# A change to a kernel

A Trainium2 kernel in Tile. Each change is traced through the code before it is run; then its result is given, and at the end why.

## The inputs

From the reference program:

~~~python
D_MODEL = 2048
BATCH = 1
SEQ = 512
DEPTH = 1
DEC_BATCH = 8
DEC_SEQ = 16
PAST_LEN = 512
CHUNK = 64
N_META = 16
MIX_WIDTH = D_MODEL
DN_WIDTH = MIX_WIDTH // 2
DN_HEAD_DIM = 128
DN_HEADS = DN_WIDTH // DN_HEAD_DIM
QKV_DIM = 3 * DN_WIDTH
CONV_W = 4
S5_WIDTH = MIX_WIDTH - DN_WIDTH
S5_GROUP_CH = 16
S5_GROUPS = S5_WIDTH // S5_GROUP_CH
S5_STATE = 64
IN_PROJ_DIM = QKV_DIM + DN_WIDTH + 2 * DN_HEADS + S5_WIDTH
FFN_HIDDEN = ((8 * D_MODEL // 3 + 255) // 256) * 256
DEEPNORM_ALPHA = (2.0 * DEPTH) ** 0.25
DEEPNORM_BETA = (8.0 * DEPTH) ** -0.25
LN_EPS = 1e-5
RMS_EPS = 1e-6
kernel_name = 'hybrid_gdn_s5_streaming_encoder'
_first_inputs = setup_inputs
_narrow_inputs = setup_inputs
~~~

The reference program's inputs, by name, type and shape:

~~~text
x_prompt: float32 [1, 512, 2048]
x_sample: float32 [8, 16, 2048]
state_conv_qkv: float32 [1, 8, 3, 3072]
state_delta: float32 [1, 8, 8, 128, 128]
state_s5_re: float32 [1, 8, 64, 64]
state_s5_im: float32 [1, 8, 64, 64]
meta_tokens: float32 [16, 2048]
ln_in_g: float32 [2048]
ln_in_b: float32 [2048]
w_in: float32 [1, 2048, 5136]
conv_w: float32 [1, 4, 3072]
dn_a_log: float32 [1, 8]
dn_dt_bias: float32 [1, 8]
dn_norm_w: float32 [1, 128]
s5_a_re: float32 [1, 64, 64]
s5_a_im: float32 [1, 64, 64]
s5_log_dt: float32 [1, 64]
s5_b_re: float32 [1, 64, 64, 16]
s5_b_im: float32 [1, 64, 64, 16]
s5_c_re: float32 [1, 64, 16, 64]
s5_c_im: float32 [1, 64, 16, 64]
s5_d: float32 [1, 1024]
s5_w_glu: float32 [1, 1024, 1024]
s5_b_glu: float32 [1, 1024]
w_out: float32 [1, 2048, 2048]
ln1_g: float32 [1, 2048]
ln1_b: float32 [1, 2048]
ffn_w_gate: float32 [1, 2048, 5632]
ffn_w_up: float32 [1, 2048, 5632]
ffn_w_down: float32 [1, 5632, 2048]
ln2_g: float32 [1, 2048]
ln2_b: float32 [1, 2048]
~~~

## The kernel

This version passes the check below. Parts that the changes do not touch are left out, as marked.

~~~python
from collections import deque
import math
from itertools import chain, cycle
from contextlib import nullcontext, ExitStack, contextmanager
import numpy as np
import concourse.bass as bass
import concourse.tile as tile
from concourse import mybir
F32 = mybir.dt.float32
F32R = mybir.dt.float32r
I32 = mybir.dt.int32
AF = mybir.ActivationFunctionType
ALU = mybir.AluOpType
ENGINES = tuple(getattr(mybir.EngineType, x) for x in ("PE", "Activation", "DVE", "Pool", "SP"))
PSUM = bass.MemoryType.PSUM
DRAM = bass.MemoryType.DRAM
P = 128
D = 2048
KT = D // P
NMETA, NPR, NSB, NSL = 16, 512, 8, 16
TP = NMETA + NPR
T = TP + NSB * NSL
# ... lines 23 to 25 left out
COL_Z, COL_A, COL_U = 3072, 4096, 4112
# ... lines 27 to 30 left out
UNITS = [(0, 112), (112, 112), (224, 112), (336, 96), (432, 96), (528, 128)]
# ... lines 32 to 35 left out
NCH = TO // 4
UORDER = (4, 5, 6, 7, 0, 1, 2, 3)
HT = TO // 2
# ... lines 39 to 42 left out
CUT = 16 + 2 * P
# ... lines 44 to 47 left out
FLAT = T * 129
TWO_PI = 2.0 * math.pi
CONST = {}
def _consts():
# ... lines 52 to 54 left out
    parts = {}
# ... lines 56 to 67 left out
    parts["cidx"] = np.tile(cidx[None, :], (P, 1))
    parts["sel32"] = (row % 32) == np.arange(32)[None, :]
    parts["dmask"] = parts["cidx"] > 0
    at, arrs = 0, []
# ... lines 72 to 79 left out
class Builder:
    def __init__(self, tc, io, stop=None):
        self.tc, self.nc, self.io, self.stop = tc, tc.nc, io, stop
# ... lines 83 to 90 left out
    def rsqrt(self, pool, x, shape, tag):
# ... lines 92 to 96 left out
        yf = yi.bitcast(F32)
        v.tensor_scalar(yi, x.bitcast(I32), -0.5, float(0x5F3759DF), op0=ALU.mult, op1=ALU.add)
        for _ in range(3):
# ... lines 100 to 103 left out
    def exp(self, pool, out, x, shape, tag):
# ... lines 105 to 111 left out
        hi, lo = 0.693359375, -2.12194440e-4
# ... lines 113 to 122 left out
    def push(self, src, kn, n):
        def load():
            raw = self.wp.tile([P, 1024], F32, name="raw", tag="raw", bufs=2)[:, : kn * n]
# ... lines 126 to 128 left out
    def halves(self, val, n):
        nc = self.nc
        w = val.shape[1]
        hi = self.wp.tile([P, 1024], F32R, name="whi", tag="whi", bufs=3)[:, :w]
        lo = self.wp.tile([P, 1024], F32R, name="wlo", tag="wlo", bufs=3)[:, :w]
# ... lines 134 to 140 left out
    def advance(self, ahead):
        while self.units and len(self.issued) < ahead:
            if not self.loaded:
                self.loaded.append(self.units[0][0]())
            self.issued.append(self.units.pop(0)[1](self.loaded.pop(0)))
        if self.units and not self.loaded:
            self.loaded.append(self.units[0][0]())
# ... lines 148 to 150 left out
    def push_quad(self, blocks, kn, n):
        names = ("11", "12", "21", "22")
        for nm in names:
            self.quads.append((blocks[int(nm[1]) - 1][int(nm[0]) - 1], kn, n))
        at = len(self.quads) - 4
        st = {}
        def raw(nm):
# ... lines 158 to 160 left out
        def total(key, x, y, op):
            o = self.wp.tile([P, 1024], F32, name="raw", tag="raw", bufs=2)[:, : kn * n]
            self.nc.vector.tensor_tensor(o, x, y, op=op)
            st[key] = o
            return o
        def make(key):
            if key == "S1":
                v = total("S1", raw("21"), raw("22"), ALU.add)
            elif key == "S2":
                v = total("S2", st["S1"], raw("11"), ALU.subtract)
            elif key == "S4":
                v = total("S4", raw("12"), st["S2"], ALU.subtract)
            elif key == "S3":
                v = total("S3", raw("11"), raw("21"), ALU.subtract)
            else:
                v = raw(key)
            return self.halves(v, n)
        return lambda key: self.units.append((lambda: None, lambda _: make(key)))
    def load_quads(self, upto):
        while len(self.raws) <= min(upto, len(self.quads) - 1):
            src, kn, n = self.quads[len(self.raws)]
            r = self.rawp.tile([P, 1024], F32, name="rq", tag="rq", bufs=self.nrq)[:, : kn * n]
            self.nc.sync.dma_start(r.rearrange("p (k n) -> p k n", n=n), src)
            self.raws.append(r)
    def build(self):
        tc, nc, io = self.tc, self.nc, self.io
        with ExitStack() as ctx:
            self.dr = ctx.enter_context(tc.tile_pool(name="dr", bufs=1, space=DRAM))
# ... lines 189 to 195 left out
            self.scr_kq = [self.dr.tile([P, 2, T], F32, name=f"scr_kq{h}") for h in range(PRE)]
            self.scr_v = [self.dr.tile([P, T], F32, name=f"scr_v{h}") for h in range(PRE)]
            self.scr_g = [self.dr.tile([FLAT], F32, name=f"scr_g{i}") for i in range(2)]
            self.scr_r = [self.dr.tile([2, FLAT], F32, name=f"scr_r{i}") for i in range(2)]
# ... lines 200 to 205 left out
            self.par = ctx.enter_context(tc.tile_pool(name="par", bufs=1, reuse_waits="tile"))
            self.wp = ctx.enter_context(tc.tile_pool(name="wp", bufs=1, reuse_waits="tile"))
# ... lines 208 to 218 left out
    def c(self, name, n=None, m=None):
        at, w = CONST[name]
        if name == "ident":
            return self.ident[: (n or P), : (m or P)]
        return self.consts[: (n or P), at - P : at - P + (m or w)]
    def queue_units(self):
        w = self.io["w_in"][0].rearrange("(k p) n -> p k n", p=P)
# ... lines 226 to 252 left out
        for j in range(22):
            for src in (wg, wu):
                self.sets.append(([[src[kh][:, :, 256 * j + P * mh : 256 * j + P * mh + P] for mh in range(2)] for kh in range(2)], 8, P))
        for j0, jn in ROUNDS:
            for q in range(4):
                self.sets.append(([[wd[kh][:, j0 : j0 + jn, 512 * q + 256 * mh : 512 * q + 256 * mh + 256] for mh in range(2)]
                                   for kh in range(2)], jn, 256))
        for i, (blocks, kn, n) in enumerate(self.sets):
# ... lines 261 to 268 left out
        for _ in LAST:
            for d in range(8):
                self.push(tail[:, :, 256 * d : 256 * d + 256], 4, 256)
    def phase_a(self):
        tc, nc, io = self.tc, self.nc, self.io
        with ExitStack() as ctx:
# ... lines 275 to 279 left out
            part = lambda pool, c, i: pool.tile([P, 8, T], F32R, name=f"h{c}{i}")
            hh = self.hx.enter_context(tc.tile_pool(name="hh0", bufs=1, reuse_waits="tile"))
            self.h_hi, self.h_lo = ([part(hh, c, 0)] for c in "hl")
            self.hx1 = ExitStack()
            hh = self.hx1.enter_context(tc.tile_pool(name="hh1", bufs=1, reuse_waits="tile"))
            self.h_hi.append(part(hh, "h", 1))
            self.h_lo.append(part(hh, "l", 1))
            cut = lambda x: x.rearrange("p k n -> p (k n)")[:, : 8 * TO].rearrange("p (k n) -> p k n", n=TO)
            self.gel = [cut(x[0]) for x in (self.h_hi, self.h_lo)]
# ... lines 289 to 291 left out
            with tc.tile_pool(name="s5", bufs=1, side="right", reuse_waits="tile") as self.s5p:
                with tc.tile_pool(name="boot", bufs=1, side="right", reuse_waits="tile") as bp:
                    self.boot(bp)
                with tc.tile_pool(name="s5u", bufs=1, side="right", reuse_waits="tile") as self.s5u:
# ... lines 296 to 298 left out
            with tc.tile_pool(name="dl", bufs=1, side="right", reuse_waits="tile") as self.dl:
                self.heads_phase()
    @contextmanager
    def behind(self, ins, engines=ENGINES):
        traced = self.nc.cur_bb.bb.instructions
        n = len(traced)
        yield
        info = mybir.DependencyInfo(mybir.DependencyClass.NoSync, mybir.DependencyReason.SCHED_ONLY)
        for i in traced[n:]:
            if i.engine in engines:
                self.tc.add_manual_dep(i, ins.name, info, reason="order")
    def drive(self, fill, jobs):
        jobs = [[x, n, lo, hi, 0] for x, n, lo, hi in jobs]
        def advance(at):
            for job in jobs:
                x, n, lo, hi, _ = job
                while job[4] <= n and job[4] * (hi - lo) < n * (at - lo):
                    job[4] += 1
                    with self.behind(self.last.ins):
                        if next(x, self) is self:
                            job[4] = n + 1
            if self.later:
                with self.behind(self.last.ins):
                    if next(self.later[0], self) is self:
                        self.later.popleft()
        at = 0
        for at, _ in enumerate(chain(*fill), 1):
            advance(at)
        while self.later or any(job[4] <= job[1] for job in jobs):
            at += 1
            advance(at)
    def pst(self, stage="prep"):
        return self.sm.tile([P, 512], F32, name=f"ps_{stage}", tag=stage)
    def transpose(self, out, in_):
        k = in_.shape[0]
        return self.nc.tensor.transpose(out, in_, self.c("ident", k, k))
    def boot(self, bp):
        nc, io = self.nc, self.io
        v, a = nc.vector, nc.scalar
        par = self.par
        self.cols = par.tile([P, 81], F32, name="cols")
# ... lines 340 to 420 stand in the diff
        self.bglu = par.tile([P, 8], F32, name="bglu")
        v.tensor_scalar(self.bglu, self.cols[:, 32:40], 0.5, None, op0=ALU.mult)
    def project(self, evac, lo=0, n=328):
        nc = self.nc
        ps = [self.pj.tile([P, 512], F32, name=f"pj{i}", tag="pj") for i in range(2)]
        for u in range(2):
            whi, wlo = self.unit(0)
            for half in range(2):
                if half:
                    with self.behind(self.last.ins):
                        self.advance(2)
                s = slice(lo + half * n, lo + half * n + n)
                for k in range(8):
                    kk = 8 * u + k
                    o = ps[half][:, :n]
                    nc.tensor.matmul(o, whi[:, k], self.h_hi[u][:, k, s], start=(kk == 0), stop=False)
                    nc.tensor.matmul(o, whi[:, k], self.h_lo[u][:, k, s], start=False, stop=False)
                    self.last = nc.tensor.matmul(o, wlo[:, k], self.h_hi[u][:, k, s], start=False, stop=(kk == KT - 1))
                    if k % 2:
# ... lines 440 to 442 left out
    def project_first(self, evac, between):
        ps = [self.pj.tile([P, 512], F32, name=f"pj{i}", tag="pj") for i in range(2)]
        units = [self.unit(0), self.unit(0)]
        for half, s in enumerate((slice(0, CUT), slice(CUT, T))):
            if half:
                yield from between
            for u, (whi, wlo) in enumerate(units):
                if half:
                    with self.behind(self.last.ins):
                        self.advance(1 + u)
                with self.behind(self.turned.ins):
                    for k in range(8):
                        kk = 8 * u + k
                        self.mm3(ps[half][:, : s.stop - s.start], whi[:, k], wlo[:, k], self.h_hi[u][:, k, s], self.h_lo[u][:, k, s], kk == 0, kk == KT - 1)
# ... lines 457 to 460 left out
    def project_ab(self, after, s, tag):
        n = s.stop - s.start
        ps = self.pst(tag)
        for k in range(KT):
            with self.behind(after.ins):
                self.mm3(ps[:16, :n], self.abw[0][:, k], self.abw[1][:, k], self.h_hi[k // 8][:, k % 8, s], self.h_lo[k // 8][:, k % 8, s], k == 0, k == KT - 1)
            if k % 2:
                yield
        self.nc.scalar.activation(self.ab[:, s], ps[:16, :n], AF.Copy)
    def decay_scalars(self, dl):
        nc, io = self.nc, self.io
        v, a = nc.vector, nc.scalar
        ab = self.ab
# ... lines 474 to 476 left out
        ps = self.pst()
        for u, (c0, n) in enumerate(UNITS):
            self.transpose(ps[:, 16 * u : 16 * u + 16], ab[:, c0 : c0 + P])
        at = dl.tile([P, 6, 16], F32, name="abt", tag="abt")
# ... lines 481 to 483 left out
        a.activation(self.beta, at[:, :, 8:16], AF.Tanh, scale=0.5)
# ... lines 485 to 513 left out
        ps = self.pst()
# ... lines 515 to 526 left out
        ps = self.pst()
# ... lines 528 to 544 left out
    def conv(self, m, out, then=None):
# ... lines 546 to 556 left out
        def rest():
# ... lines 558 to 561 left out
            v.tensor_scalar(y, xp[:, 0:YCW], self.cw[:, 0, m : m + 1], None, op0=ALU.mult)
            for i in range(1, 4):
                yield
                v.scalar_tensor_tensor(y, xp[:, i : i + YCW], self.cw[:, i, m : m + 1], y, op0=ALU.mult, op1=ALU.add)
            ys = yc[:, 531:683].rearrange("p (b c) -> p b c", c=19)[:, :, 0:16]
            dst = out
            ds = dst[:, TP:].rearrange("p (b c) -> p b c", c=16)
            a.activation(dst[:, 0:TP], yc[:, 0:TP], AF.Tanh)
            a.activation(ds, ys, AF.Tanh)
            yield
            v.scalar_tensor_tensor(dst[:, 0:TP], dst[:, 0:TP], 1.0, yc[:, 0:TP], op0=ALU.add, op1=ALU.mult)
            v.scalar_tensor_tensor(ds, ds, 1.0, ys, op0=ALU.add, op1=ALU.mult)
            if then:
                then()
        self.later.append(rest())
    def s5_phase(self):
        self.left = 0
        fill = [self.project_u(*at) if kind == "u" else self.stored(*at) for kind, *at in FIRST]
        pool = lambda name: self.s5x.enter_context(self.tc.tile_pool(name=name, bufs=1, side="right", reuse_waits="tile"))
# ... lines 581 to 586 stand in the diff
        def work():
            self.s5x.close()
            self.s5w = pool("s5w")
            self.s5_work()
            return
            yield
        jobs = [(self.s5_boot(bp), 8, 0, 32), (self.decay_scalars(bp), 4, 17, 38), (work(), 1, 39, 40)]
        for m in range(8):
            at = 58 + 22 * m
            jobs.append((self.s5_tables(m), 12, max(at - 20, 41), at + 2))
            for t in range(4):
                jobs.append((self.s5_tile(m, t), 5 + SLACK, at + 6 * t, at + 6 * t + 5 + SLACK))
        self.drive(fill, jobs)
    def stored(self, h, i):
        t = self.s5u.tile([P, T], F32, name="cd", tag="cd", bufs=1)
        dst = (self.scr_kq[h][:, 1], self.scr_kq[h][:, 0], self.scr_v[h])[i]
        yield from self.conv((h, 8 + h, 16 + h)[i], t, lambda: self.nc.sync.dma_start(dst, t))
    def heads_phase(self):
        self.head = {}
# ... lines 606 to 613 left out
        for h in range(H):
            at = PERIOD * h
            jobs.append((self.delta_prep(h), 23, at, at + 23))
            jobs.append((self.delta_double(h), 8, at + 30, at + 54))
            jobs.append((self.delta_scan(h), 35, at + 54, at + 2 * PERIOD + 2))
        jobs.append((self.gelu(), 8, 290, 390))
        jobs.append((self.glu_load(), 1, 396, 397))
        jobs.append((self.glu_split(), 4, 408, 422))
        self.drive(fill, jobs)
        self.nc.sync.dma_start(self.io["o_conv"], self.co)
    def qkv(self, h):
        kq = self.dl.tile([P, 2, T], F32, name="kq", tag="kq", bufs=3)
        yield from self.conv(h, kq[:, 1])
        yield from self.conv(8 + h, kq[:, 0])
        vf = self.dl.tile([P, T], F32, name="vf", tag="vf", bufs=1)
# ... lines 629 to 631 left out
        (u0, u1, n), at = GROUPS[g], BASES[g]
# ... lines 633 to 635 left out
        (u0, u1, n), at = GROUPS[g], BASES[g]
        return flat[at : at + (u1 - u0) * n * 129].rearrange("(b x) -> b x", x=16 * 129)[:, : 16 * P].rearrange(
            "b (j i) -> b j i", i=P)[:, :, 0:16]
    def inv16(self, h, gt, rt, tt):
        nc, dl = self.nc, self.dl
        v = nc.vector
        sg, sr = self.scr_g[h % 2], self.scr_r[h % 2]
# ... lines 643 to 649 left out
        rows, at = [], 0
        for u0, u1, n in GROUPS:
            rows.append(slice(at, at + (u1 - u0) * n // 16))
            at = rows[-1].stop
        for g, (u0, u1, n) in enumerate(GROUPS):
# ... lines 655 to 668 left out
        for s in (4, 8):
            n = 8 // s
            mid = pr[:, 512 : 512 + n * s * s]
            for right in range(2):
                for k in range(n):
                    lo, hi = slice(2 * s * k, 2 * s * k + s), slice(2 * s * k + s, 2 * s * k + 2 * s)
# ... lines 675 to 677 left out
                    else:
                        x, y = t0[:, lo, lo], blk[:, lo, hi]
# ... lines 680 to 682 left out
                if right:
                    for k in range(n):
                        lo, hi = slice(2 * s * k, 2 * s * k + s), slice(2 * s * k + s, 2 * s * k + 2 * s)
                        p = pr[:, k * s**3 : (k + 1) * s**3].rearrange("b (r c k) -> b r c k", c=s, k=s)
                        v.tensor_reduce(t0[:, lo, hi], p, axis=mybir.AxisListType.X, op=ALU.add)
# ... lines 688 to 692 left out
        for c in range(2):
            for g in range(3):
                nc.sync.dma_start(self.diag(sr[c], g), (t0, t1)[c][rows[g]])
        for c, dst in ((1, tt), (0, rt)):
            for g, (u0, u1, n) in enumerate(GROUPS):
                nc.sync.dma_start(dst[:n, u0:u1, :n], self.square(sr[c], g))
    def delta_prep(self, h):
# ... lines 700 to 702 left out
        if h < PRE:
            kq = self.dl.tile([P, 2, T], F32, name="kq", tag="kq", bufs=3)
            vf = self.dl.tile([P, T], F32, name="vf", tag="vf", bufs=1)
# ... lines 706 to 709 left out
        def per_unit(name, bufs=2):
# ... lines 711 to 713 left out
        def tmp(name, bufs=2):
# ... lines 715 to 719 left out
        for u, (c0, n) in enumerate(UNITS):
            cs = slice(c0, c0 + n)
            p1 = self.pst("prep")
            mm(p1[:n, : 2 * n].rearrange("p (a b) -> p a b", a=2), kq[:, 0, cs], kq[:, :, cs], start=True, stop=True)
# ... lines 724 to 730 left out
            p3 = self.pst("prep")
            for j, src in enumerate((kq[:, 0, cs], kq[:, 1, cs], vf[:, cs])):
                self.transpose(p3[:n, j * P : (j + 1) * P], src)
            for j in range(2):
                a.activation(tmp("jk", 1)[:n], p3[:n, j * P : j * P + P], AF.Square, accum_out=ss[:n, j, u : u + 1])
            a.activation(kd[:n, u], p3[:n, 0:P], AF.Copy, scale=self.kdec[:n, u, h : h + 1])
# ... lines 737 to 751 left out
        for i, x in enumerate((neg[:, SU : SU + 1], self.egc[:, SU, h : h + 1])):
# ... lines 753 to 758 left out
    def delta_double(self, h):
# ... lines 760 to 765 left out
        def turn():
            ps = self.pst("inv")
            for u in range(5):
                self.transpose(ps[:96, u * 96 : u * 96 + 96], rt[:96, u, :96])
            return ps[:96, :480].rearrange("p (u i) -> p u i", i=96)
        gm, pp = self.gm16, self.pp16
        g.tensor_tensor(upper(gm), upper(gt[:96, 0:5, :96]), upper(self.c("lv16", 96, 96)[:, None]).to_broadcast([96, 5, 3, 16]), op=ALU.mult)
        ps = self.pst("inv")
# ... lines 774 to 777 left out
        ps = self.pst("inv")
# ... lines 779 to 810 left out
    def delta_scan(self, h):
        nc, dl = self.nc, self.dl
        v, a = nc.vector, nc.scalar
        kq, qk, kd, vc, _, rt, _, s_, neg, qe, own = self.head.pop(h)
# ... lines 815 to 819 left out
        for _ in chain_:
# ... lines 821 to 825 left out
        for _ in own_:
# ... lines 827 to 832 left out
        for u, (_, n) in enumerate(UNITS):
# ... lines 834 to 836 left out
        for u0, u1, n in GROUPS:
# ... lines 838 to 841 left out
            lo = max(UNITS[u0][0], NMETA)
            a.activation(of[:, lo - NMETA : UNITS[u1 - 1][0] + n - NMETA], ps[:, lo - UNITS[u0][0] : (u1 - u0) * n], AF.Copy, scale=self.dnw)
        nc.sync.dma_start(self.scr_o[h * P : (h + 1) * P], of)
    def scan_tmp(self, name, bufs=2):
# ... lines 846 to 855 left out
    def scan_chain(self, h, kq, qk, kd, vc, rt, s_, neg, ms):
        nc, dl, io = self.nc, self.dl, self.io
# ... lines 858 to 860 left out
        for u, (c0, n) in enumerate(UNITS[:SU]):
            cs = slice(c0, c0 + n)
# ... lines 863 to 881 left out
            s_new = dl.tile([P, P], F32, name="st", tag="st", bufs=3)
# ... lines 883 to 892 left out
        nc, dl, io = self.nc, self.dl, self.io
        v, a, g = nc.vector, nc.scalar, nc.gpsimd
        mm = nc.tensor.matmul
        u, (c0, _) = SU, UNITS[SU]
# ... lines 897 to 911 left out
        ps = self.pst("seq")
# ... lines 913 to 938 left out
        yield from self.project(evac, lo=NMETA, n=320)
        nc.sync.dma_start(self.scr_z[h * P : (h + 1) * P], zs)
    def s5_boot(self, bp):
# ... lines 942 to 946 left out
        def small(name, n=32):
            return bp.tile([P, n], F32, name=name)
# ... lines 949 to 974 left out
        sn, cs = small("s5sin"), small("s5cos")
        a.activation(cs, r, AF.Abs)
        a.activation(sn, r, AF.Sin)
        a.activation(cs, cs, AF.Sin, scale=-1.0, bias=self.halfpi)
        self.lam = sp.tile([P, 2, 32], F32, name="lam")
        lr, li = self.lam[:, 0], self.lam[:, 1]
        v.tensor_tensor(lr, mag, cs, op=ALU.mult)
# ... lines 982 to 1024 left out
        nc, io, sp = self.nc, self.io, self.s5p
# ... lines 1026 to 1032 left out
        at = 0
        for t, src in ((self.s5par, "s5"), (self.bt, "s5"), (self.ct, "s5"), (self.x0, "s5"), (self.cw, "conv"), (self.sc, "conv")):
# ... lines 1035 to 1040 left out
        nc.scalar.activation(self.cw, self.cw, AF.Copy, scale=0.5)
# ... lines 1042 to 1050 left out
    def project_u(self, m):
        nc = self.nc
        a = nc.scalar
        uf = self.uf[m % len(self.uf)]
# ... lines 1055 to 1089 left out
        for _ in chain(self.powers(m, self.bb, self.bp4[m % 2], (3, 2, 1, 0), False, "b"),
                       self.powers(m, self.ct, self.hz[m % 2], (0, 1, 2, 3, 4), True, "c")):
            next(rot, None)
            yield
        for _ in rot:
# ... lines 1095 to 1106 left out
        a.activation(ec, ec, AF.Identity, bias=self.magic[:, 1:2])
# ... lines 1108 to 1123 left out
        a.activation(es, es, AF.Sin, scale=w)
        a.activation(ec, ec, AF.Sin, scale=-w, bias=self.halfpi)
        yield
    def s5_tile(self, m, t):
# ... lines 1128 to 1160 left out
        pv = self.pst("inv")
# ... lines 1162 to 1176 left out
        a.activation(dk, self.c("dmask")[:, None, :].to_broadcast([P, 2, EXT]), AF.Copy, scale=self.r4[:, tt : tt + 1])
# ... lines 1178 to 1183 left out
        for _ in range(SLACK):
            yield
        py = self.pst("seq")
# ... lines 1187 to 1191 left out
        for _ in range(2):
# ... lines 1193 to 1197 left out
    def split(self, k, val, scale=None):
        nc = self.nc
        for t, (hi, lo) in enumerate(self.mix):
            src, h, l = val[:, P * t : P * t + P], hi[:, k], lo[:, k]
            if scale is None:
                nc.scalar.activation(h, src, AF.Copy)
                nc.vector.tensor_sub(l, src, h.bitcast(F32))
            else:
                nc.scalar.activation(h, src, AF.Copy, scale=scale)
                nc.vector.scalar_tensor_tensor(l, src, scale, h.bitcast(F32), op0=ALU.mult, op1=ALU.subtract)
    def gelu(self):
        nc, dl = self.nc, self.cv
        v, a = nc.vector, nc.scalar
        for m in range(8):
            yf = self.dl.tile([P, 4, NCH], F32, name="yf", tag="gy", bufs=2)
            t = dl.tile([P, 4, NCH], F32, name="gt_", tag="yc", bufs=1)
            nc.sync.dma_start(yf, self.scr_y[m * P : (m + 1) * P])
            a.activation(t, yf, AF.Square)
            v.tensor_scalar(t, t, 0.044715, 1.0, op0=ALU.mult, op1=ALU.add)
            v.tensor_tensor(t, t, yf, op=ALU.mult)
            a.activation(t, t, AF.Tanh, scale=math.sqrt(2.0 / math.pi))
            e = self.dl.tile([P, TO], F32, name="ge", tag="gy", bufs=2)
            v.scalar_tensor_tensor(e.rearrange("p (c j) -> p j c", j=4), t, 1.0, yf, op0=ALU.add, op1=ALU.mult)
            nc.sync.dma_start(self.scr_e[m * P : (m + 1) * P], e)
            yield
    def glu_load(self):
# ... lines 1224 to 1226 left out
        def load():
# ... lines 1228 to 1231 left out
            es.append(e)
        self.more = load
        for _ in range(4):
            load()
        yield
    def glu_split(self):
        nc = self.nc
        hi, lo = self.gel
        es = self.gelv
        assert self.left == 1
        for k in range(8):
            nc.scalar.activation(hi[:, k], es[k], AF.Copy)
            nc.vector.tensor_sub(lo[:, k], es[k], hi[:, k].bitcast(F32))
# ... lines 1245 to 1249 left out
    def glu_start(self):
# ... lines 1251 to 1253 left out
        vp = self.hx.enter_context(self.tc.tile_pool(name="vals", bufs=1, reuse_waits="tile"))
# ... lines 1255 to 1260 left out
    def glu(self, m):
        nc = self.nc
        hi, lo = self.gel
        whi, wlo = self.unit(0)
        ps = [self.pj.tile([P, 512], F32, name=f"pj{i}", tag="pj") for i in range(2)]
        for i in range(2):
            s = slice(HT * i, HT * i + HT)
            for k in range(8):
                assert k <= self.halved
                self.mm3(ps[i][:, :HT], whi[:, k], wlo[:, k], hi[:, k, s], lo[:, k, s], k == 0, k == 7)
                if k % 2:
                    yield
            if i == 0:
                with self.behind(self.last.ins):
                    self.advance(2)
        for i in range(2):
            s = slice(HT * i, HT * i + HT)
            t = self.cv.tile([P, HT], F32, name="gtanh", tag="xp", bufs=2)
            e = self.gval[:, m, s]
            nc.scalar.activation(t, ps[i][:, :HT], AF.Tanh, scale=0.25, bias=self.bglu[:, m : m + 1])
            nc.vector.scalar_tensor_tensor(e, t, 1.0, e, op0=ALU.add, op1=ALU.mult)
    def mm3(self, out, sh, sl, mh, ml, first, last):
# ... lines 1283 to 1285 left out
        self.last = mm(out, sl, mh, start=False, stop=last)
# ... lines 1287 to 1298 left out
    def phase_b(self):
        tc, nc, io = self.tc, self.nc, self.io
        with ExitStack() as ctx:
# ... lines 1302 to 1305 left out
            self.mix = [[self.slot(f"mix{t}{c}", [P, KT, P]) for c in "hl"] for t in range(5)]
            with self.hx, tc.tile_pool(name="wk", bufs=1, reuse_waits="tile") as self.wk:
# ... lines 1308 to 1314 left out
    def xsrc(self, t):
        if t < 4:
            return self.io["x_prompt"][0, P * t : P * t + P]
        return self.io["x_sample"].rearrange("b t d -> (b t) d")
    def row(self, rp, name, ap, scale):
        r = rp.tile([P, D], F32, name=f"row_{name}", tag="row", bufs=2)
        self.nc.sync.dma_start(r, ap.to_broadcast([P, D]))
        if scale is not None:
            self.nc.scalar.activation(r, r, AF.Copy, scale=scale)
        return r
    def ln_cols(self, pool, stats, tag, rows=P, keep=None):
        v = self.nc.vector
        n = len(stats)
        mv = pool.tile([P, n, 2], F32, name=f"{tag}_mv")[:rows]
        h = pool.tile([P, n], F32, name=f"{tag}_h")[:rows]
        y = pool.tile([P, n], I32, name=f"{tag}_y")[:rows]
        t = pool.tile([P, n], F32, name=f"{tag}_t")[:rows]
        nm = pool.tile([P, n], F32, name=f"{tag}_nm")[:rows]
        yf = y.bitcast(F32)
        cols = range(n)
        c = lambda x, i: x[:, i : i + 1]
        for i in cols:
            v.bn_aggr(mv[:, i], stats[i])
# ... lines 1338 to 1349 stand in the diff
        tc, nc, io = self.tc, self.nc, self.io
        v, a, g = nc.vector, nc.scalar, nc.gpsimd
        with tc.tile_pool(name="acc", bufs=1, side="right", reuse_waits="tile") as ap:
            acc = [ap.tile([P, D], F32, name=f"acc{t}", tag="acc", bufs=6) for t in range(5)]
            stt = [ap.tile([P, 4, 6], F32, name=f"stt{t}") for t in range(5)]
            col1 = self.cols[:, 41:73]
            rows = []
            for src in (io["ln_in_g"], io["ln_in_b"]):
                for c in range(2):
                    r = self.rawp.tile([P, 1024], F32, name="rq", tag="rq", bufs=self.nrq)
                    nc.sync.dma_start(r, src[None, 1024 * c : 1024 * c + 1024].to_broadcast([P, 1024]))
                    a.activation(r, r, AF.Copy, scale=ALPHA)
                    rows.append(r)
            def residual(t):
                x = acc[t]
                nc.sync.dma_start(x, self.xsrc(t))
                rs, nm = (self.lnst[:, 1 + t, i : i + 1] for i in range(2))
                a.activation(x, x, AF.Identity, scale=rs, bias=nm)
                for c in range(2):
# ... lines 1369 to 1371 left out
            def block(n, toks, hook=None):
                ps = {t: self.bank("m") for t in toks}
                for u in UORDER:
                    whi, wlo = self.unit()
                    for t in toks:
                        hi, lo = self.mix[t]
                        for k in range(2):
                            kk = 2 * u + k
                            self.mm3(ps[t], hi[:, kk], lo[:, kk], whi[:, k], wlo[:, k], kk == 2 * UORDER[0], kk == 2 * UORDER[-1] + 1)
                    if hook:
                        hook()
                for t in toks:
                    s = acc[t][:, 512 * n : 512 * n + 512]
                    v.tensor_tensor(s, s, ps[t], op=ALU.add)
                    v.bn_stats(stt[t][:, n], s)
            vals = {}
            def scaled(t, f):
                if t < 3:
                    a.activation(acc[t], acc[t], AF.Identity, scale=f[0], bias=f[1])
                else:
                    for c in range(2):
                        s = acc[t][:, 1024 * c : 1024 * c + 1024]
                        if c:
                            a.activation(s, s, AF.Identity, scale=f[0], bias=f[1])
                        else:
                            v.tensor_scalar(s, s, f[0], f[1], op0=ALU.mult, op1=ALU.add)
                vals[t] = ap.tile([P, KT, P], F32, name=f"val{t}", tag="acc", bufs=6)
            def turn(t, q):
                ps = self.bank("x")
                for k in range(4):
                    self.transpose(ps[:, k * P : k * P + P], acc[t][:, (4 * q + k) * P : (4 * q + k + 1) * P])
                def copy():
                    for k in range(4 * q, 4 * q + 4):
                        o, i_ = vals[t][:, k], ps[:, (k % 4) * P : (k % 4 + 1) * P]
                        if k % 4 == 3:
                            v.tensor_scalar(o, i_, col1[:, k : k + 1], col1[:, 16 + k : 17 + k], op0=ALU.mult, op1=ALU.add)
                        else:
                            a.activation(o, i_, AF.Identity, scale=col1[:, k : k + 1], bias=col1[:, 16 + k : 17 + k])
                    if q == 3:
                        for c in range(2):
                            nc.sync.dma_start(self.scr_x[c].rearrange("k p n -> p k n")[:, :, P * t : P * t + P], vals[t][:, 8 * c : 8 * c + 8])
                return copy
            def put(nm, src, c0, w):
                hi, lo = (x[:, :, c0 : c0 + w] for x in self.x1[nm])
                if nm in ("B11", "B21"):
                    v.tensor_copy(hi, src)
                else:
                    a.activation(hi, src, AF.Copy)
                (v if nm in ("T1", "T2") else g).tensor_sub(lo, src, hi.bitcast(F32))
            def halves(i):
                a, b = 64 * i, HT + 64 * i
                return vals[a // P][:, :, a % P : a % P + 64], vals[b // P][:, :, b % P : b % P + 64]
# ... lines 1424 to 1447 left out
            def firsts():
                f = self.ln_cols(ap, stt[0:3], "ln1a")
                for nm in ("B11", "B21"):
                    self.x1[nm] = tuple(self.slot(f"{nm}{x}", [P, 8, HT]) for x in "hl")
# ... lines 1452 to 1454 left out
                for n in range(13):
                    if n < 12:
                        copies.append(turn(n // 4, n % 4))
# ... lines 1458 to 1463 left out
                    if n % 4 == 0 and n:
                        t = n // 4 - 1
                        w = P if t < 2 else 64
                        for c, nm in enumerate(("B11", "B21")):
                            puts.append(lambda c=c, nm=nm, t=t, w=w: put(nm, vals[t][:, 8 * c : 8 * c + 8, 0:w], P * t, w))
# ... lines 1469 to 1472 left out
                self.x1["T1"] = tuple(self.slot(f"T1{x}", [P, 8, HT]) for x in "hl")
# ... lines 1474 to 1485 left out
            for _ in gen:
                pass
            for nm in ("T2", "B22"):
                self.x1[nm] = tuple(self.slot(f"{nm}{x}", [P, 8, HT]) for x in "hl")
            f = self.ln_cols(ap, stt[3:5], "ln1b")
            last = self.factors
# ... lines 1492 to 1496 left out
            parts = [(t, q) for t in (3, 4) for q in range(4)]
            steps = {0: [("T2", 0)], 2: [("T1", 1)], 3: [("T1", 2)], 4: [("T2", 1)], 5: [("T2", 2)], 6: [("T1", 3)], 7: [("T1", 4)]}
            copy = None
            for n, (t, q) in enumerate(parts):
                if n % 2 == 0:
                    mat, nm = todo.pop(0)
                    with self.behind(last.ins, ENGINES[2:3]):
# ... lines 1504 to 1506 left out
                copy = turn(t, q)
                for st in steps.get(n, ()):
                    step(*st)
            copy()
            for st in [("T2", 3), ("T2", 4)] + [(nm, i) for nm in ("T3", "B22", "T4") for i in range(5) if (nm, i) != ("T3", 0)]:
                step(*st)
# ... lines 1513 to 1518 left out
    def x1prod(self, nm):
        hi, lo = self.x1[nm]
        return self.product(self.unit(), lambda k: (hi[:, k], lo[:, k]), 8)
    def ffn(self):
        tc, nc, io = self.tc, self.nc, self.io
        v, a = nc.vector, nc.scalar
        self.x1 = {}
        with tc.tile_pool(name="tx3", bufs=1, side="right", reuse_waits="tile") as tx:
            self.x1["T3"] = tuple(tx.tile([P, 8, HT], F32R, name=f"T3{x}") for x in "hl")
# ... lines 1528 to 1530 left out
            with tc.tile_pool(name="tx4", bufs=1, side="right", reuse_waits="tile") as tx4:
                hi, lo = self.x1["T4"] = tuple(tx4.tile([P, 8, HT], F32R, name=f"T4{x}") for x in "hl")
                with tc.tile_pool(name="ff", bufs=1, side="right", reuse_waits="tile") as fp:
# ... lines 1534 to 1536 left out
                    v.tensor_sub(lo, t, hi.bitcast(F32))
                    self.gate_up(fp)
        with tc.tile_pool(name="accf", bufs=1, side="right", reuse_waits="tile") as ap:
            acc = [ap.tile([P, 2, 2, TO], F32, name=f"acf{q}") for q in range(4)]
            with tc.tile_pool(name="dq", bufs=1, side="right", reuse_waits="tile") as dq:
                self.pbx.close()
                with tc.tile_pool(name="pd", bufs=1, space=PSUM, reuse_waits="tile") as self.pd:
                    self.down(acc, dq)
                self.pb = self.pbx.enter_context(tc.tile_pool(name="pb2", bufs=2, space=PSUM, reuse_waits="tile"))
            with tc.tile_pool(name="rows2", bufs=1, side="right", reuse_waits="tile") as rp:
                g2 = self.row(rp, "g2", io["ln2_g"], None)
                b2 = self.row(rp, "b2", io["ln2_b"], None)
                with self.pbx, tc.tile_pool(name="tail", bufs=1, reuse_waits="tile") as tp:
                    self.finish(acc, tp, g2, b2)
    def product(self, w, x, kn, cols=None, out=None):
        ps = self.bank("m")[:, :HT] if out is None else out
# ... lines 1553 to 1558 left out
    def gate_up(self, fp):
# ... lines 1560 to 1563 left out
        parts, made = iter(()), [0]
# ... lines 1565 to 1573 left out
        def pieces(hq, rows, dst):
            flat = hq.rearrange("p a n -> p (a n)")
            hi, lo = (dst[:, c].rearrange("p a n -> p (a n)") for c in range(2))
# ... lines 1577 to 1588 left out
        for j in range(22):
# ... lines 1590 to 1622 left out
            if j < 20:
                self.sums(hq)
                parts = pieces(hq, 7, self.scr_h[j])
            else:
                parts = pieces(hq, 4, self.scr_t[j - 20])
        for _ in parts:
            pass
    def hidden(self, j, g, pool=None):
        at, w = ((0, 3), (3, 4))[g]
# ... lines 1632 to 1683 left out
    def finish(self, acc, tp, g2, b2):
        nc, io = self.nc, self.io
        v, a, g = nc.vector, nc.scalar, nc.gpsimd
        x2, st2 = {}, {}
        def turn(t, q):
            if q == 0:
                x2[t] = self.actp.tile([P, D], F32, name=f"x2{t}", tag="slot", bufs=10)
                st2[t] = tp.tile([P, 4, 6], F32, name=f"st2{t}")
            ps = self.bank("x")
            f = acc[q].rearrange("p a b n -> p (a b) n")
            for k in range(4):
                self.transpose(ps[:, P * k : P * k + P], f[:, k, P * t : P * t + P])
            v.bn_stats(st2[t][:, q], ps)
            a.activation(x2[t][:, 512 * q : 512 * q + 512], ps, AF.Copy)
        def factors(ts):
            return dict(zip(ts, self.ln_cols(tp, [st2[t] for t in ts], f"ln2{len(ts)}")))
        def norm(t, f, pool):
            rs, nm = f[t]
            dst = io["o_y_p"][0, P * t : P * t + P] if t < 4 else io["o_y_s"].rearrange("b t d -> (b t) d")
            for c in range(4):
                s = slice(512 * c, 512 * c + 512)
                x = x2[t][:, s]
                a.activation(x, x, AF.Identity, scale=rs, bias=nm)
                e = g if c in pool else v
                e.tensor_tensor(x, x, g2[:, s], op=ALU.mult)
                e.tensor_tensor(x, x, b2[:, s], op=ALU.add)
                if c % 2:
                    s = slice(512 * c - 512, 512 * c + 512)
                    nc.sync.dma_start(dst[:, s], x2[t][:, s])
        toks = []
        for at, w in LAST:
# ... lines 1715 to 1775 left out
    io, arrays = {}, {}
    for name, a in _arrays(inputs).items():
        arrays[f"in_{name}"] = a
        io[name] = nc.dram_tensor(f"in_{name}", a.shape, mybir.dt.from_np(a.dtype), kind="ExternalInput").ap()
    for name, shape in _OUTS:
        io[name] = nc.dram_tensor(name, shape, F32, kind="ExternalOutput").ap()
# ... lines 1782 to 1785 left out
~~~

## The check

Each version is built for the chip and then run in the instruction-level simulator with its race detector on. The run must end, and the outputs must be finite and agree with the reference within bounds. A version can fail by a data race, a semaphore race, a deadlock, NaN or inf, wrong values, a read of memory that it has not written, or a refusal by the build. The simulator fills memory that was never written with NaN and refuses most reads of bytes that still belong to an earlier tile. Tile gives a tile its slot at its first write; tiles of one tag take their slots in the order in which the code first writes them, while other ready work may be reordered; a deadlock over slots is found when the kernel is built.

## Change 1, to the kernel above

~~~diff
--- before.py
+++ after.py
@@ -340,81 +340,73 @@
         nc.scalar.dma_start(self.cols, io["vecs"])
         gcol, bcol = self.cols[:, 0:16], self.cols[:, 16:32]
         self.lnst = par.tile([P, 6, 2], F32, name="lnst")
-        tiles = [(io["meta_tokens"], 0, 16)]
-        tiles += [(io["x_prompt"][0, P * i : P * i + P], 16 + P * i, P) for i in range(4)]
-        tiles += [(io["x_sample"].rearrange("b t d -> (b t) d"), TP, P)]
-        xts = []
-        for src, c0, n in tiles:
-            xt = bp.tile([P, D], F32, name="xt", tag="xt", bufs=4)
-            nc.sync.dma_start(xt[:n], src)
-            xts.append(xt)
+        groups = [[(io["meta_tokens"], 16)] + [(io["x_prompt"][0, P * i : P * i + P], P) for i in range(2)],
+                  [(io["x_prompt"][0, P * i : P * i + P], P) for i in (2, 3)] + [(io["x_sample"].rearrange("b t d -> (b t) d"), P)]]
+        xs, sts = [], []
+        for g, group in enumerate(groups):
+            x = bp.tile([P, 3, D], F32, name="xt", tag="xt", bufs=2)
+            for i, (src, n) in enumerate(group):
+                nc.sync.dma_start(x[:n, i], src)
+            xs.append(x)
+            sts.append(bp.tile([P, 3, 4, 6], F32, name=f"st{g}"))
+        raw = bp.tile([P, KT, 16], F32, name="abw")
+        nc.sync.dma_start(raw, io["w_in"][0, :, COL_A : COL_A + 16].rearrange("(k p) n -> p k n", p=P))
+        nc.gpsimd.memset(sts[0], 0.0)
         vals, norms = [], []
-        def parts(i, after):
-            _, c0, n = tiles[i]
-            with self.behind(after.ins):
-                last = i > 3
-                for c in range(4):
-                    k = slice(4 * (c % 2), 4 * (c % 2) + 4)
-                    src = vals[i][:, 4 * c : 4 * c + 4, :n]
-                    hi, lo = (x[c // 2][:, k, c0 : c0 + n] for x in (self.h_hi, self.h_lo))
-                    v.tensor_copy(hi, src)
-                    (v if last and c > 1 else nc.gpsimd).tensor_sub(lo, src, hi.bitcast(F32))
-        sts = []
-        def stats(i):
-            if i < len(tiles):
-                n = tiles[i][2]
-                st = bp.tile([P, 4, 6], F32, name="st", tag="st", bufs=3)
+        def stats(g):
+            for i, (_, n) in enumerate(groups[g]):
                 for q in range(4):
-                    v.bn_stats(st[:n, q], xts[i][:n, 512 * q : 512 * q + 512])
-                sts.append(st)
-        def norm(i):
-            n = tiles[i][2]
-            xt = xts[i]
-            (rs, nm), = self.ln_cols(bp, [sts[i][:n]], f"lni{i}", n, self.lnst[:n, i])
-            stats(i + 1)
-            if i > 1:
-                parts(i - 2, norms[-1])
-            if i == 0:
-                norms.append(a.activation(xt[:n], xt[:n], AF.Identity, scale=rs, bias=nm))
-            else:
-                norms.append(v.tensor_scalar(xt[:n], xt[:n], rs, nm, op0=ALU.mult, op1=ALU.add))
+                    v.bn_stats(sts[g][:n, i, q], xs[g][:n, i, 512 * q : 512 * q + 512])
+        def norm(g):
+            fs = self.ln_cols(bp, [sts[g][:, i] for i in range(3)], f"lni{g}", keep=self.lnst[:, 3 * g : 3 * g + 3])
+            for i, (_, n) in enumerate(groups[g]):
+                x = xs[g][:n, i]
+                rs, nm = (f[:n] for f in fs[i])
+                if n < P:
+                    a.activation(x, x, AF.Identity, scale=rs, bias=nm)
+                else:
+                    norms.append(v.tensor_scalar(x, x, rs, nm, op0=ALU.mult, op1=ALU.add))
+        def turn(g):
+            w = (CUT, T - CUT)[g]
+            val = bp.tile([P, KT, CUT], F32, name="val") if g == 0 else bp.tile([P, 3, D], F32, name="xt", tag="xt", bufs=2)
+            if g:
+                val = val.rearrange("p i d -> p (i d)").rearrange("p (k n) -> p k n", n=w)
+            vals.append(val)
+            for k in range(KT):
+                ps = self.pst(("prep", "inv", "seq")[k % 3])
+                at = 0
+                for i, (_, n) in enumerate(groups[g]):
+                    self.turned = self.transpose(ps[:, at : at + n], xs[g][:n, i, k * P : k * P + P])
+                    at += n
+                a.activation(val[:, k], ps[:, :w], AF.Identity, scale=gcol[:, k : k + 1], bias=bcol[:, k : k + 1])
+        def parts(g):
+            cs = (slice(0, CUT), slice(CUT, T))[g]
+            for c in range(4):
+                k = slice(4 * (c % 2), 4 * (c % 2) + 4)
+                src = vals[g][:, 4 * c : 4 * c + 4]
+                hi, lo = (x[c // 2][:, k, cs] for x in (self.h_hi, self.h_lo))
+                v.tensor_copy(hi, src)
+                v.tensor_sub(lo, src, hi.bitcast(F32))
         stats(0)
-        for i, (src, c0, n) in enumerate(tiles):
-            with self.behind(norms[-1].ins) if i else nullcontext():
-                norm(i)
-            xt = xts[i]
-            val = bp.tile([P, KT, P], F32, name="val", tag="val", bufs=3)
-            vals.append(val)
-            if i == 5:
-                self.ab = self.s5p.tile([16, T], F32, name="ab")
-                for _ in self.project_ab(self.turned, slice(0, CUT), "inv"):
-                    pass
-            for q in range(4):
-                ps = self.pst(("prep", "inv", "seq")[(4 * i + q) % 3])
-                for k in range(4 * q, 4 * q + 4):
-                    with self.behind(self.last.ins) if i == 5 else nullcontext():
-                        self.turned = self.transpose(ps[:, (k % 4) * P : (k % 4) * P + n], xt[:n, k * P : k * P + P])
-                for k in range(4 * q, 4 * q + 4):
-                    a.activation(val[:, k, :n], ps[:, (k % 4) * P : (k % 4) * P + n], AF.Identity,
-                                 scale=gcol[:, k : k + 1], bias=bcol[:, k : k + 1])
-            if i == 2:
-                raw = bp.tile([P, KT, 16], F32, name="abw")
-                nc.sync.dma_start(raw, io["w_in"][0, :, COL_A : COL_A + 16].rearrange("(k p) n -> p k n", p=P))
-                hi, lo = self.abw = [self.s5p.tile([P, KT, 16], F32R, name=f"abw{c}") for c in "hl"]
-                nc.gpsimd.tensor_copy(hi, raw)
-                nc.gpsimd.tensor_sub(lo, raw, hi.bitcast(F32))
-            if i in (3, 4):
-                with self.behind(norms[-1].ins):
-                    self.advance(i - 2)
-        for i in (4, 5):
-            parts(i, norms[-1])
-        zt = bp.tile([P, FLAT // 123], F32, name="zt")
-        nc.gpsimd.memset(zt, 0.0)
+        norm(0)
+        turn(0)
+        with self.behind(norms[-1].ins):
+            stats(1)
+            norm(1)
+        self.ab = self.s5p.tile([16, T], F32, name="ab")
+        hi, lo = self.abw = [self.s5p.tile([P, KT, 16], F32R, name=f"abw{c}") for c in "hl"]
+        nc.gpsimd.tensor_copy(hi, raw)
+        nc.gpsimd.tensor_sub(lo, raw, hi.bitcast(F32))
+        parts(0)
+        with self.behind(norms[-1].ins):
+            self.advance(1)
+            self.advance(2)
+        turn(1)
+        parts(1)
+        for _ in self.project_ab(self.turned, slice(0, CUT), "inv"):
+            pass
         with self.behind(norms[-1].ins):
             self.late_consts()
-            for sr in self.scr_r:
-                for c in range(2):
-                    nc.scalar.dma_start(sr[c].rearrange("(p x) -> p x", p=123), zt[:123])
         self.booted = norms[-1]
         self.dnw = self.apar.tile([P, 1], F32, name="dnw")
         v.tensor_scalar(self.dnw, self.cols[:, 40:41], 0.5, None, op0=ALU.mult)
@@ -581,6 +573,10 @@
         self.uf = [self.s5u.tile([P, 4, EXT], F32, name=f"uf{i}") for i in range(2)]
         for t in self.uf:
             self.nc.gpsimd.memset(t, 0.0)
+        zt = self.uf[1].rearrange("p j k -> p (j k)")[:123, : FLAT // 123]
+        for sr in self.scr_r:
+            for c in range(2):
+                self.nc.scalar.dma_start(sr[c].rearrange("(p x) -> p x", p=123), zt)
         bp = pool("boot2")
         with self.behind(self.booted.ins):
             self.s5_loads(bp)
@@ -1338,12 +1334,12 @@
         v.tensor_scalar(h, mv[:, :, 1], LN_EPS, -0.5, op0=ALU.add, op1=ALU.mult)
         v.tensor_scalar(y, h.bitcast(I32), -0.5, float(0x5F3759DF - 2**22 - 2**30), op0=ALU.mult, op1=ALU.add)
         for it in range(3):
-            for i in cols:
-                v.scalar_tensor_tensor(c(t, i), c(yf, i), c(h, i), c(yf, i), op0=ALU.mult, op1=ALU.mult)
-            o = yf if keep is None or it < 2 else keep[:, 0:1]
+            v.tensor_tensor(t, yf, yf, op=ALU.mult)
+            v.tensor_tensor(t, t, h, op=ALU.mult)
+            o = yf if keep is None or it < 2 else keep[:, :, 0]
             v.scalar_tensor_tensor(o, t, 1.5, yf, op0=ALU.add, op1=ALU.mult)
         if keep is not None:
-            yf, nm = keep[:, 0:1], keep[:, 1:2]
+            yf, nm = keep[:, :, 0], keep[:, :, 1]
         self.factors = v.scalar_tensor_tensor(nm, mv[:, :, 0], -1.0, yf, op0=ALU.mult, op1=ALU.mult)
         return [(c(yf, i), c(nm, i)) for i in cols]
     def w_out(self):
~~~

### Trace

1. Hunks in order.
- Hunk 1 (`boot`): six token tiles become two groups of three. Tag `xt` goes from [P, D] with bufs=4 to [P, 3, D] with bufs=2. Tags `st` and `val` give way to `st0`, `st1` and one `val` [P, KT, CUT]; the second `val` is a third tile of tag `xt`. `ln_cols` is called with three columns and `keep=self.lnst[:, 3g:3g+3]`. Transposes go one PSUM tile per k, tags prep/inv/seq. `project_ab`, `abw` and `advance` move; `zt` and its DMAs leave.
- Hunk 2 (`s5_phase`): `scr_r` is zeroed from `self.uf[1]`.
- Hunk 3 (`ln_cols`): the Newton step becomes two `tensor_tensor` ops, and `keep` becomes 3-D.

2. Shapes. CUT = 272, T = 656, T − CUT = 384. Group 0 holds 16 + 128 + 128 = 272 columns and group 1 holds 384. `at` runs 0, 16, 144 in group 0 and 0, 128, 256 in group 1, ending at 272 and 384, both within the 512 columns of a `pst` tile. For g = 1 the view of the [P, 3, 2048] tile is 6144 elements = 16 × 384, so `n=w` divides exactly. The old offsets were 0, 16, 144, 272, 400, 528, and the new layout puts the same tokens in the same columns.

3. Slots of tag `xt`, bufs=2. Three tiles carry the tag: `xs[0]`, `xs[1]`, and `vals[1]`. `xs[0]` and `xs[1]` take both slots at their DMAs. `vals[1]` is first written by `a.activation(val[:, 0], ...)` in `turn(1)`. Can it get a slot? It needs `xs[0]` released. The readers of `xs[0]` are `stats(0)`, `norm(0)` and the transposes of `turn(0)`. None of these depends on `vals[1]`. The transposes of `turn(0)` need PSUM tiles freed by activations into `val` (g = 0), which has its own tag. So `xs[0]` is released after k = 15 of `turn(0)` and `vals[1]` takes slot 0, while `xs[1]` is read in slot 1.

4. Could a PSUM cycle arise from that wait? `turn(1)` PSUM tiles of prep/inv/seq are first written after those of `turn(0)` in code order: k = 0 prep, 1 inv, 2 seq, ..., 15 prep, then again from prep. All `turn(0)` transposes therefore get their slots before the `turn(1)` tiles of the same tag do. A `turn(1)` activation waiting for slot 0 holds a PSUM tile that only later tiles of its tag need. On PE the `turn(0)` transposes can all run, so no cycle forms.

5. Unwritten rows in group 0. The meta DMA writes `x[:16, 0]` only. `bn_stats` reads `xs[0][:16, 0]`, the normalisation reads `xs[g][:n, i]`, and the transpose reads `xs[g][:n, i, ...]`, so rows 16 to 127 of column 0 are never touched. `bn_aggr` however reads `sts[0][:, 0]` on all 128 rows. Rows 16 to 127 come from `nc.gpsimd.memset(sts[0], 0.0)`, which precedes `stats(0)` in code; the overlap is a tracked write-after-write. The read is of written bytes. `sts[1]` is fully written, 3 × 4 × 128 rows.

6. Values on those rows. `bn_aggr` aggregates six-word records that are all zero, counts included. Does it give 0 or 0/0? The Trainium skill does not say. If mean and variance come out 0, h = −0.5e-5 and the rsqrt gives about 316, finite. If they come out NaN, it sits in `mv`, `h`, `y`, `t` and `lnst[16:, 0]`. Downstream, `rs, nm = (f[:n] ...)` cuts to 16 rows for the meta tile, and `residual` reads `self.lnst[:, 1 + t, ...]`, columns 1 to 5. Column 0 rows 16 upward reach no printed output. A NaN could show only on the way, and the printed lines do not establish one.

7. `ln_cols`. Old: t = (y·h)·y. New: t = y·y, then t = t·h; the same product, with different rounding. Magnitudes: y² ≈ 1/(var + eps) is at most about 1e5, no overflow. `keep` is `lnst[:, 0:3]` or `lnst[:, 3:6]`, shape [P, 3, 2]; `keep[:, :, 0]` is [P, 3] with step 2, matching `t`, `yf` and `mv[:, :, 0]`. On it = 2 the output is `keep[:, :, 0]` and the input is still the old `yf`. `c(yf, i)` is then a [P, 1] fp32 scalar. Column 1 + t maps to prompt 0, 1 (g = 0, i = 1, 2), prompt 2, 3 and sample (g = 1), as `xsrc` expects. The printed callers in `w_out` and `finish` pass no `keep`. All inputs start at partition 0.

8. Order of `norms`. After `norm(0)`, `norms` holds two DVE ops, so `norms[-1]` exists. `stats(1)` and `norm(1)` are placed behind prompt 1's op; `norms[-1]` is evaluated on entry, so no instruction depends on itself. Later blocks go behind the sample op, which does not depend on `advance` or `late_consts`.

9. `project_ab(self.turned, slice(0, CUT), "inv")`. It reads `abw` hi/lo, written by the Pool copy and subtract above, and `h_hi`/`h_lo[:, :, 0:272]`, written by `parts(0)`: c = 0 gives part 0, k 0:4; c = 1 part 0, k 4:8; c = 3 part 1, k 4:8, from `vals[0][:, 12:16]`. It sits behind the last transpose of `turn(1)`, and its `inv` tile is also after `turn(1)` in code order, so the two orders agree. The old edge from transposes to `self.last` is gone and nothing now points backward. Both `advance` calls used `wp` tags with the same counts as before.

10. PSUM use in `turn`. Three transposes write disjoint columns of one tile, nothing accumulates, and one ACT read follows. The page on PSUM in the Trainium skill states that transposes packed into one bank are fine for this reason. The read `ps[:, :w]` covers exactly the written columns on 128 partitions.

11. Space in `bp`, per partition. Old: xt 4 × 8 KiB = 32, val 3 × 8 KiB = 24, zt 688 × 4 B ≈ 2.7, total about 59 KiB. New: xt 2 × 24 KiB = 48, val 16 × 272 × 4 B = 17 KiB, total 65 KiB. Growth is about 6 KiB. The other live pools are partly left out, so the total cannot be formed; after `bp` closes, `s5u`, `boot2` and `s5w` use that side.

12. Hunk 2. FLAT = 656 × 129 = 84624 = 123 × 688, so each DMA writes all of `sr[c]`. The source needs 4 × EXT ≥ 688, that is EXT ≥ 172. The definition of EXT is left out. NCH = TO // 4, and with five token tiles TO = 640, NCH = 160. EXT must then exceed NCH by 12; lead columns for the nine sequences would be needed, and the line is not printed. The source is zero from the `memset` just above. `project_u(1)` later writes `uf[1]`, a write-after-read on a tile that is tracked, so it waits for the four DMAs. The readers of `scr_r` in `inv16` come in `heads_phase`, ordered by the DRAM tile dependency.

13. Weighing. No fault is certain from the printed lines. Possible ones, in order of meeting: a build refusal from the 6 KiB growth or from the 688-column slice of `uf[1]`; a NaN from `bn_aggr` over zero records on rows 16 to 127. The riskiest new access is that `bn_aggr` read of `sts[0][:, 0]`, closed as a read by `nc.gpsimd.memset(sts[0], 0.0)` and kept from the outputs by `f[:n]` and `lnst[:, 1 + t]`. The version is expected to pass.

Verdict before the run: it passes the check (chance of passing: 60 in 100).

### Result

The version produced NaN or inf.

~~~text
NonfiniteError: lni0_mv_145 has 112 nan elements, 29.166666666666668%
~~~

## Trying a fix

Step 6 left this case open: `lni0_mv_145` is `mv` of group 0, and 112 is rows 16 to 127 of the meta column, 29.17 percent of 128 × 3 elements. Those filler records need nonzero counts; a fill of 1.0 supplies them and leaves real records alone.

~~~diff
--- before.py
+++ after.py
@@ -352,5 +352,5 @@
         raw = bp.tile([P, KT, 16], F32, name="abw")
         nc.sync.dma_start(raw, io["w_in"][0, :, COL_A : COL_A + 16].rearrange("(k p) n -> p k n", p=P))
-        nc.gpsimd.memset(sts[0], 0.0)
+        nc.gpsimd.memset(sts[0], 1.0)
         vals, norms = [], []
         def stats(g):
~~~

With every filler word 1.0, counts, means and spreads are positive, so the aggregate is likely mean 1 and variance 1, and the Newton steps stay finite. `stats(0)` still overwrites all used rows. The build was passed before this message, so space, slots and the `uf[1]` slice did not refuse it. What remains is a fault later in the run, such as a race or wrong value, which the NaN may have hidden. Chance of passing: 86 in 100.

The patched version passed the check.

The run confirms that the filler value of `sts[0]` was the fault and that the rest of change 1 passes the check; the patched version was not run on a chip. It removes the NaN where it arose, adds no order and gives up no part of the change. By the printed lines it changes only values that no output uses, so it satisfies the check and leaves the outputs as they were. That the words are counts, means and spreads was assumed. Cutting `bn_aggr` to 16 rows for the meta column would not be enough alone: rows 16 to 127 of that column of `mv` would then be unwritten, and the full-height read `mv[:, :, 1]` would still meet them, so `mv` would need a fill of its own, or the reads after it the same cut.

## Why change 1 failed

The deciding rule comes from the result: a NaN in an intermediate operand can stop the run, whether or not it reaches an output. The kernel before the change was protected by `[sts[i][:n]]` and the row count `n`, which kept `bn_aggr` to the rows that `bn_stats` had filled.

By the code, only the checker objects (not run on a chip). `f[:n]` cuts to 16 rows, and `residual` reads `self.lnst[:, 1 + t, ...]`. The Trainium skill's page "VectorE: DVE Perf Modes" says that partition lanes have no path between them.

The trace in hindsight. Step 6 asked the right question, "Does it give 0 or 0/0?", and named the right rows, but left it open with "the printed lines do not establish one". It had already noted "counts included". Counts that sum to zero make 0/0 the outcome to expect.

Step 13 then closed the place with "kept from the outputs by `f[:n]` and `lnst[:, 1 + t]`". It assumed that a NaN confined to unused rows is tolerated, although the check lists NaN or inf as a failure, and step 6 had itself said that a NaN could show "on the way". The full-height read `mv[:, :, 1]` stands in the printed `ln_cols`, and the diff shows `[:n]` and `n` dropped from the call.

The other two suspicions, the 6 KiB growth and the 688-column slice of `uf[1]`, were not faults: the patched version has both and passes.

To carry over. When a change widens an operation to padding rows and fills them with `memset`, carry the filler value through the arithmetic: zero records into `bn_aggr` gave NaN here. The check can stop on an intermediate NaN that an instruction reads, even in rows that no output uses.
